# A change to a kernel

A Trainium2 kernel in raw Bass. Each change is traced through the code before it is run; then its result is given, and at the end why.

## The inputs

From the reference program:

~~~python
D_MODEL = 1024
BATCH = 1
SEQ = 1024
DEPTH = 1
DEC_BATCH = 8
DEC_SEQ = 4
PAST_LEN = 2048
PAGE_SIZE = 128
NORM_EPS = 1e-6
SSD_D_INNER = D_MODEL
SSD_HEAD_DIM = 64
SSD_N_HEADS = SSD_D_INNER // SSD_HEAD_DIM
SSD_N_GROUPS = 4
SSD_D_STATE = 128
SSD_CONV = 4
SSD_CHUNK = 128
SSD_CONV_DIM = SSD_D_INNER + 2 * SSD_N_GROUPS * SSD_D_STATE
ATT_WINDOWS = (128, 512, 2048)
ATT_DILATIONS = (1, 4, 16)
ATT_N_GROUPS = 3
ATT_HEADS = 8
ATT_HEAD_DIM = 64
ATT_WIDTH = ATT_HEADS * ATT_HEAD_DIM
ROPE_DIM = ATT_HEAD_DIM // 4
ROPE_THETA = 500000.0
MEM_LEN = 256
MEM_HEADS = 4
MEM_HEAD_DIM = 128
MEM_WIDTH = MEM_HEADS * MEM_HEAD_DIM
N_BRANCHES = 3
IN_SIZES = (SSD_D_INNER, SSD_CONV_DIM, SSD_N_HEADS, ATT_N_GROUPS * 3 * ATT_WIDTH, ATT_WIDTH, MEM_WIDTH, MEM_WIDTH, N_BRANCHES * D_MODEL)
D_IN_PROJ = sum(IN_SIZES)
NEG_INF = -1e30
kernel_name = 'hybrid_ssd_dilated_attn_decoder_step'
~~~

The reference program's inputs, by name, type and shape:

~~~text
x_prompt: float32 [1, 1024, 1024]
x_sample: float32 [8, 4, 1024]
mem_prompt: float32 [1, 256, 1024]
cache_win128_kv: float32 [8, 128, 2, 8, 64]
cache_win512_kv: float32 [8, 512, 2, 8, 64]
cache_win2048_kv: float32 [8, 2048, 2, 8, 64]
cache_mem_kv: float32 [8, 256, 2, 4, 128]
state_conv: float32 [8, 3, 2048]
state_ssm: float32 [8, 16, 64, 128]
norm_in_w: float32 [1024]
w_in: float32 [1024, 12304]
conv_w: float32 [4, 2048]
conv_b: float32 [2048]
dt_bias: float32 [16]
a_log: float32 [16]
d_skip: float32 [16]
ssd_norm_w: float32 [1024]
mem_norm_w: float32 [1024]
w_mem_kv: float32 [1024, 1024]
w_br_ssd: float32 [1024, 1024]
w_br_att: float32 [512, 1024]
w_br_mem: float32 [512, 1024]
w_out: float32 [1024, 1024]
norm_f_w: float32 [1024]
~~~

## The kernel

This version passes the check below. Parts that the changes do not touch are left out, as marked.

~~~python
from contextlib import ExitStack
import numpy as np
import concourse.bass as bass
from concourse import mybir
F32 = mybir.dt.float32
F32R = mybir.dt.float32r
ALU = mybir.AluOpType
ACT = mybir.ActivationFunctionType
AX = mybir.AxisListType.X
P = 128
D = 1024
KT8 = D // P
SEQ = 1024
NB = SEQ // P
BS, TS = 8, 4
NS = BS * TS
TOK = SEQ + NS
MEM = 256
HEADS, HD = 8, 64
AW = HEADS * HD
MH, MD = 4, 128
GROUPS = ((128, 1), (512, 4), (2048, 16))
NG = len(GROUPS)
SH, SP, SG, SN = 16, 64, 4, 128
CONV = 4
CD = D + 2 * SG * SN
C_Z, C_XBC, C_DT = 0, D, D + CD
C_QKV = C_DT + SH
C_ZATT = C_QKV + NG * 3 * AW
C_QMEM = C_ZATT + AW
C_ZMEM = C_QMEM + MH * MD
C_GATE = C_ZMEM + MH * MD
EPS = 1e-6
CW = 256
THIRD = TOK // 3
OROW = AW + 2 * HEADS
HROW = OROW // 2
HH = HEADS // 2
NFT = 48
FT_XBC, FT_GATE, FT_QMEM, FT_ZMEM = 0, 16, 40, 44
# ... lines 41 to 86 left out
CONST, CONST_AT = constants()
NCONST = CONST.shape[1]
NAMES = ['x_prompt', 'x_sample', 'mem_prompt', 'cache_win128_kv', 'cache_win512_kv', 'cache_win2048_kv',
         'cache_mem_kv', 'state_conv', 'state_ssm', 'norm_in_w', 'w_in', 'conv_w', 'conv_b', 'dt_bias', 'a_log',
         'd_skip', 'ssd_norm_w', 'mem_norm_w', 'w_mem_kv', 'w_br_ssd', 'w_br_att', 'w_br_mem', 'w_out', 'norm_f_w']
N_MEM_FILL, N_TAIL_FILL, N_SAMPLE_FILL = 8, 2, 8
PASSES = ((1, 4),)
PASS_AT = {1: 0}
def plan():
    chunks, sched = [], []
    def chunk(kind, detail, src, col):
        chunks.append((kind, detail, src, col))
        return len(chunks) - 1
# ... lines 100 to 105 left out
    fill_src += [("z", i, "w_in", C_Z + CW * i) for i in range(4)]
    fill_src += [("feat", FT_GATE + 2 * i, "w_in", C_GATE + CW * i) for i in list(range(4, 12)) + list(range(4))]
    def project(n):
        kind = chunks[n][0]
# ... lines 110 to 113 left out
        elif kind == "feat":
            steps = [("feat", n, f, j) for f in range(2) for j in range(3)]
            if chunks[n][1] < FT_GATE:
                steps = steps[:4] + [("silu", n, 0)] + steps[4:] + [("silu", n, 1)]
        else:
# ... lines 119 to 121 left out
    def unit(*u):
        units.append(u)
        return len(units) - 1
    def beside(todo, fillers):
        steps = []
        for n in fillers:
            steps += [[s] for s in project(n) + [("split", n)]]
        return around(todo, steps)
    def heads_steps(qkv):
        steps, waiting = [], []
        for n in qkv:
            kind = chunks[n][0]
            for t in range(NB + 1):
                now = [waiting.pop(0)] if len(waiting) >= 3 or (kind == "v" and waiting) else []
                steps.append(now + [("tok", n, t)])
                if kind != "v" and t < NB:
                    waiting.append(("turn", n, t))
            steps.append([("split", n)])
        return steps
    def around(todo, steps):
        groups = []
        for i in range(len(todo) + 1):
            cur, old = todo[i:i + 1], todo[i - 1:i] if i else []
            groups.append([("scores", a) for a in cur] + [("ptrans", a) for a in old])
            groups.append([("softmax", a) for a in cur])
            groups.append([("pv", a) for a in old])
        return spread(groups, steps)
    def spread(groups, steps):
        out, done = [], 0
        for i, g in enumerate(groups):
            out += g
            upto = len(steps) * (i + 1) // len(groups)
            for step in steps[done:upto]:
                out += step
            done = upto
        return out
# ... lines 158 to 173 left out
    def take(k):
        got = []
        for _ in range(k):
            if fill_src:
                got.append(chunk(*fill_src.pop(0)))
        return got
# ... lines 180 to 195 left out
    def gate_steps(k):
        steps = []
        for n in take(k):
            steps += [[s] for s in project(n) + [("split", n)]]
        return steps
# ... lines 201 to 208 left out
    for n, x in enumerate(sets):
        group.append(("skey", n))
        weight += 1 if x[3] is not None else (TS if x[0] == "att" else 2)
        if weight >= 4:
            side.append(group)
# ... lines 214 to 257 left out
def build_program(nc, io, outs):
# ... lines 259 to 304 left out
    for s in feats:
        feat_no.setdefault((s[1], s[2]), len(feat_no))
    is_conv = {k: chunks[k[0]][1] < FT_GATE for k in feat_no}
    conv_no = {}
    for k in feat_no:
# ... lines 310 to 318 left out
    def half_free(g, h):
        return n_mem if g == 0 else first_att[g - 1, h] + NB
# ... lines 321 to 329 left out
    def place_of(u, k):
        return (k - sum(u >= at for at in perm_at.values()) % 2) % KT8
    with ExitStack() as ctx:
        def sem(name):
            return ctx.enter_context(nc.semaphore(name))
        def sb(stack, name, shape, dt=F32):
            return stack.enter_context(nc.sbuf_tensor(name, shape, dt))
        def dram(name, shape):
            return nc.dram_tensor(name, shape, F32, kind="Internal").ap()
        featT = dram("feat_T", [NFT, P, TOK])
        zrow = dram("z_rows", [TOK, D])
        zarow = dram("z_att_rows", [TOK, AW])
# ... lines 342 to 344 left out
        tailT = dram("tail_T", [16, P, 35])
        accT = dram("acc_T", [KT8, P, TOK])
        bank = [ctx.enter_context(nc.psum_tensor(f"bank{i}", [P, 512], F32)) for i in range(8)]
        con = sb(ctx, "con", [P, NCONST])
        def table(name):
            a, b = CONST_AT[name]
            return con[:, a:b]
# ... lines 352 to 407 left out
        QT = sb(area, "QT", [P, 4, SEQ])
        KTt = sb(area, "KT", [P, 4, SEQ])
        V = sb(area, "V", [P, NB, AW])
# ... lines 411 to 419 left out
        NRING = 6
# ... lines 421 to 452 left out
        yBl = sb(area, "y_s_lo", [P, KT8, TOK], F32R)
        gate2 = sb(area, "gate2", [P, TOK])
        acc2 = sb(area, "acc2", [P, TOK])
        yraw2 = sb(area, "yraw2", [P, TOK])
        acc1 = sb(area, "acc1", [P, TOK])
# ... lines 458 to 520 left out
        def wsrc(n):
            _, _, src, col = chunks[n]
            if src == "att+mem":
                halves = [io["w_br_att"][:, col:col + CW], io["w_br_mem"][:, col:col + CW]]
            else:
                halves = [io[src][512 * i:512 * i + 512, col:col + CW] for i in range(2)]
            return [a.rearrange("(k p) n -> p k n", p=P) for a in halves]
        def token_cols(buf, k, g, b):
            if g == 2 and PASSES[PASS_AT.get(2, 0)][1] == 4:
                lo = 2 * P * (b % 4) + b // 4
                return buf[:, k, lo:lo + 2 * P - 1:2]
            return buf[:, k, P * b:P * b + P]
        def kv_rows(g, b, kv, c0, n):
            out = outs[2 + g].rearrange("a t s h d -> (a t) s (h d)")[:, kv, c0:c0 + n]
            if g == 0:
                return [(0, P, out)] if b == NB - 1 else []
            if g == 1:
                return [(0, P, out.rearrange("(i r) c -> r i c", r=4)[b // 2])] if b % 2 else []
            return [(0, P, out.rearrange("(i r) c -> r i c", r=8)[b])]
        def perm_pairs(i, buf, spare):
            at = range(KT8) if i % 2 == 0 else range(KT8 - 1, -1, -1)
            steps = [(buf[:, a, :], buf[:, b, :].bitcast(F32)) for a, b in zip(at, at[1:])]
            return steps + [(buf[:, at[-1], :], spare)]
        def perm_from(i):
            return 0 if i % 2 == 0 else KT8 - 1
        def perm_out(i, dst):
            old, new = PASSES[i]
            if old == 4 and new == 8:
                return dst[:, 0:SEQ].rearrange("p (e r n) -> p r e n", e=2, r=4)
            return dst[:, 0:SEQ].rearrange("p (r n) -> p r n", r=new if old == 1 else SEQ // old)
        def perm_in(i, src):
            old, new = PASSES[i]
            if old == 4 and new == 8:
                return src[:, 0:SEQ].rearrange("p (r n e) -> p r e n", e=2, r=4)
            return src[:, 0:SEQ].rearrange("p (n r) -> p r n", r=new if old == 1 else SEQ // old)
# ... lines 556 to 568 left out
        def feat_done_stores(k):
            return 16 * (k // 2)
        n_qz = 2 * MH
        def qz_stored(eng):
            for j in range(2):
                eng.wait_ge(s_fst[j], 16 * n_qz // 2)
        def kept(ft):
            return qmem[:, ft - FT_QMEM, :] if ft < FT_ZMEM else zmem[:, ft - FT_ZMEM, :]
        def norm_src(i):
            if i < 2:
                return io["mem_prompt"].rearrange("a (n p) d -> (a n) p d", p=P)[i], P
            if i < 10:
                return io["x_prompt"].rearrange("a (n p) d -> (a n) p d", p=P)[i - 2], P
            return io["x_sample"].rearrange("b t d -> (b t) d"), NS
        def norm_dst(i, hi, q):
            ks = slice(4 * q, 4 * q + 4)
            if i < 2:
                return (memTh if hi else memTl)[:, ks, P * i:P * i + P]
            n = P if i < 10 else NS
            return (hTh if hi else hTl)[:, ks, P * (i - 2):P * (i - 2) + n]
        def keys(a):
            u = units[a]
            if u[0] == "mem":
                return 2, None, 0
            _, g, b, _ = u
            if g == 2:
                return 1, "two", b
            if b == 0 or (g == 1 and b % 2 == 0):
                return 1, "diag", b
            return 2, "prev", b - 1
# ... lines 599 to 643 left out
        s_eb = sem("s_eb")
        s_ec = sem("s_ec")
        s_gs = sem("s_gs")
        s_eld = [sem(f"s_eld{i}") for i in range(2)]
        s_en = sem("s_en")
        s_eo = sem("s_eo")
        s_es = sem("s_es")
        s_est = [sem(f"s_est{i}") for i in range(2)]
        s_et = sem("s_et")
        s_fs = sem("s_fs")
        s_fst8 = sem("s_fst8")
        s_ft = sem("s_ft")
        s_g1 = sem("s_g1")
        s_kv = [sem(f"s_kv{i}") for i in range(6)]
        s_m = sem("s_m")
        s_mgd = sem("s_mgd")
        s_mge = sem("s_mge")
        s_mgl = [sem(f"s_mgl{i}") for i in range(2)]
        s_mgm = sem("s_mgm")
        s_mgs = [sem(f"s_mgs{i}") for i in range(2)]
        s_mgt = sem("s_mgt")
        s_mgx = sem("s_mgx")
        s_mh = sem("s_mh")
        s_ml = sem("s_ml")
        s_par = sem("s_par")
        s_p1 = sem("s_p1")
        s_p1st = [sem(f"s_p1st{i}") for i in range(2)]
        s_pjv = sem("s_pjv")
        s_s0 = sem("s_s0")
        s_s0a = sem("s_s0a")
        s_s0p = sem("s_s0p")
        s_sa = sem("s_sa")
        s_sb1 = sem("s_sb1")
        s_sb2 = sem("s_sb2")
        s_sc5 = sem("s_sc5")
        s_sc6 = sem("s_sc6")
        s_skA = sem("s_skA")
        s_qsh = sem("s_qsh")
        s_qsl = sem("s_qsl")
        s_qb = sem("s_qb")
        s_km = sem("s_km")
        s_kr = sem("s_kr")
        s_od = sem("s_od")
        s_oT = sem("s_oT")
        s_skD = sem("s_skD")
        s_sks = sem("s_sks")
        s_skt = sem("s_skt")
        s_sm = sem("s_sm")
        s_sn = sem("s_sn")
        s_snc = sem("s_snc")
        s_snp = sem("s_snp")
        s_so = sem("s_so")
        s_sost = sem("s_sost")
        s_sp = sem("s_sp")
        s_spz = sem("s_spz")
        s_sqc = sem("s_sqc")
        s_sqt = sem("s_sqt")
        s_sv = sem("s_sv")
        s_sx = sem("s_sx")
        s_szt = sem("s_szt")
        s_tl = sem("s_tl")
# ... lines 705 to 737 left out
        def fraw_of(c):
            return fraw_a if c % 2 == 0 else fraw_b
        def kv_loads(i):
            return 16 * len(range(i, 2 * len(sets), NRING))
        def odiag(j):
            return turned_rows[:, AW * j:AW * j + AW]
        def prev_slot(b):
            return yst[:, :, :] if b % 2 else xflat[:, D:2 * D].rearrange("p (i n) -> p i n", i=8)
        def btb(b):
            return (Lflat if b % 2 == 0 else xflat)[0:NS, 512:1024]
        def sprev(b):
            return state if b % 2 == 0 else xdt
        def snew(b):
            return (Lflat[:, D:2 * D] if b % 2 == 0 else yo[:, :]).rearrange("p (i n) -> p i n", i=8)
        def ya_slot(k):
            return (yraw, acc1, acc0)[k % 3][:, :]
        def acc_of(ft):
            return acc0 if ft in (0, 2, 4) else acc1
        raw_gates = [chunks[s[1]][1] + s[2] for s in sched[sched.index(("ssd_dA",)):] if s[0] == "feat" and s[3] == 2]
        gate_no, n_sig = {}, 0
        for ft in range(KT8):
            n_sig += sum(FT_GATE + 8 * (i + 1) + ft in raw_gates for i in range(2))
            gate_no["p1", ft] = n_sig
        for ft in range(KT8):
            n_sig += FT_GATE + ft in raw_gates
            gate_no["p2", ft] = n_sig
        yb_at = (0, 1, 2, 0, 1, 2, 0, 0)
        acc_use = [sum((f in (0, 2, 4)) == (ft in (0, 2, 4)) for f in range(ft)) for ft in range(KT8)]
        n_acc = (3, 5)
        def yb_slot(k):
            return (yraw2, gate2, acc2)[yb_at[k]][:, :]
        def yst_of(c):
            return yst if c < NB else yst2
        def Lm_of(c, q):
            if c < NB:
                return Lm[:, 4 * q:4 * q + 4, :]
            return Lflat[0:NS, P * q:P * q + P].rearrange("p (h n) -> p h n", h=4)
        def D_of(c, q):
            m = P if c < NB else NS
            return bank[3 + q % 2][0:m, 0:4 * m].rearrange("p (h n) -> p h n", h=4)
# ... lines 778 to 781 left out
        def wait_row_stores(eng, s):
            for i in range(4):
                eng.wait_ge(s_row[i], 16 * stored_before[slots_before[s]][i])
            for i in range(2):
                eng.wait_ge(s_ost[i], 16 * o_stores_before[-1][i])
        def wait_part1_stores(eng):
            eng.wait_ge(s_vst, 16 * v_stores_total)
            for i in range(4):
                eng.wait_ge(s_row[i], 16 * stored_before[-1][i])
            for i in range(2):
                eng.wait_ge(s_fst[i], feat_done_stores(stored_feats["sout", 2] - 2 + 1 - i))
                eng.wait_ge(s_ost[i], 16 * o_stores_before[-1][i])
            for i in range(2):
                eng.wait_ge(s_tail[i], 16 * 16)
        def gates_stored(eng):
            for i in range(2):
                eng.wait_ge(s_fst[i], 16 * ((len(feat_no) - i + 1) // 2))
        def merge_free(eng):
            eng.wait_ge(s_pv, len(units))
        def late_free(eng):
            eng.wait_ge(s_sost, 32)
            eng.wait_ge(s_sv, len(sets))
        def last_free(eng):
            eng.wait_ge(s_tls, 16 * 9)
            for i in range(2):
                eng.wait_ge(s_est[i], 16 * BS // 2)
        block = ctx.enter_context(nc.Block())
        @block.sync
        def _(sp):
            def load_prev(b):
                src = io["state_ssm"][b].rearrange("h p n -> (h p) n").rearrange("(i q) n -> q i n", q=P)
                sp.dma_start(prev_slot(b), src).then_inc(s_eld[b % 2], 16)
            for s in sched:
# ... lines 815 to 846 left out
                elif s[0] == "sprep":
                    g = s[1]
                    if g == 0:
# ... lines 850 to 854 left out
                        for h in range(MH):
                            sp.dma_start(mq[:, h, :], featT[FT_QMEM + h, :, SEQ:]).then_inc(s_spz, 16)
                            sp.dma_start(mzs[:, h, :], featT[FT_ZMEM + h, :, SEQ:]).then_inc(s_spz, 16)
                        sp.dma_start(zas[0:NS, :], zarow[SEQ:]).then_inc(s_spz, 16)
                    else:
# ... lines 860 to 887 left out
                elif s[0] == "yal":
                    k = s[1]
                    if k == 0:
                        late_free(sp)
                    if k >= 3:
                        sp.wait_ge(s_yal, k - 2)
                    sp.dma_start(ya_slot(k), yT[8 + k]).then_inc(s_kv[k % 3], 16)
                    if k == 7:
                        gates_stored(sp)
                        for i in range(2):
                            sp.dma_start(gate1[:, i, :], featT[FT_GATE + 8 * (i + 1)]).then_inc(s_g1, 16)
                elif s[0] == "yb":
                    k = s[1]
                    if k == 0:
                        last_free(sp)
                        for i in range(2):
                            sp.wait_ge(s_yst[i], 16 * (5 - i))
                    if yb_at[k] in yb_at[:k]:
                        old = max(x for x in range(k) if yb_at[x] == yb_at[k])
                        sp.wait_ge(s_yal, KT8 + old + 1)
                    sp.dma_start(yb_slot(k), yT[k]).then_inc(s_kv[yb_at[k]], 16)
                elif s[0] == "p1" and s[3] == 0 and s[4] == 0:
                    ft = chunks[s[1]][1] + s[2]
                    if ft == 0:
                        continue
                    sp.wait_ge(s_p1, ft)
                    for i in range(2):
                        sp.dma_start(gate1[:, i, :], featT[FT_GATE + 8 * (i + 1) + ft]).then_inc(s_g1, 16)
                elif s[0] == "p2" and s[3] == 0:
                    ft = chunks[s[1]][1] + s[2]
                    if ft == 0:
                        sp.wait_ge(s_yal, KT8 + 6)
                        for i in range(2):
                            sp.wait_ge(s_p1st[i], 16 * n_acc[i])
                    else:
                        sp.wait_ge(s_m, 3 * ft)
                    sp.dma_start(gate2[:, :], featT[FT_GATE + ft]).then_inc(s_g1, 16)
                    sp.dma_start(acc2[:, :], accT[ft]).then_inc(s_g1, 16)
                elif s == ("ssd", 0, 0) or s[0] == "ssd" and s[2] == 3 and s[1] < NB:
                    c = s[1] + 1 if s[2] else 0
                    if c == 0:
                        late_free(sp)
                    else:
                        sp.wait_ge(s_do, c)
                    if c < NB:
                        sp.dma_start(xc[:, :, :], featT[0:16, :, P * c:P * c + P].rearrange("f p n -> p f n")).then_inc(s_xc, 16)
                    else:
                        sp.dma_start(xcs, featT[0:16, :, SEQ:].rearrange("f p n -> p f n")).then_inc(s_xc, 16)
                        load_prev(0)
                    if c == 0:
                        sp.dma_start(zt[:, :], zrow[0:P]).then_inc(s_zt, 16)
                elif s[0] == "ssd" and s[2] == 4 and s[1] < NB:
                    c = s[1] + 1
                    sp.wait_ge(s_dyd, c)
                    m = P if c < NB else NS
                    sp.dma_start(zt[0:m, :], zrow[P * c:P * c + m]).then_inc(s_zt, 16)
                elif s == ("ssd", NB, 0):
                    for i in range(2):
                        sp.wait_ge(s_yst[i], 16 * 4)
                    load_prev(1)
                elif s[0] == "ssd_sb" and s[1] + 2 < BS:
                    sp.wait_ge(s_en, s[1] + 1)
                    load_prev(s[1] + 2)
                elif s[0] == "tail":
                    late_free(sp)
                    sp.dma_start(tails, tailT.rearrange("f p n -> p f n")).then_inc(s_tl, 16)
                elif s[0] == "out":
                    _, n, t = s
# ... lines 956 to 966 left out
        def _(pool):
# ... lines 968 to 975 left out
            for s in sched:
                if s[0] == "tok":
# ... lines 978 to 989 left out
                    else:
                        c = slot_of[s]
                        if not slot_stores[c]:
                            continue
                        if kind in ("q", "k"):
# ... lines 995 to 1018 left out
                elif s[0] == "feat" and s[3] == 2:
# ... lines 1020 to 1028 left out
                    elif ft >= FT_QMEM:
                        pool.dma_start(featT[ft, :, SEQ:], kept(ft)[:, SEQ:]).then_inc(s_fst[k % 2], 16)
                    else:
                        pool.dma_start(featT[ft], fstage[:, k % 2, :]).then_inc(s_fst[k % 2], 16)
                elif s[0] == "silu":
                    k = feat_no[(s[1], s[2])]
                    pool.wait_ge(s_silu, conv_no[(s[1], s[2])] + 1)
                    pool.dma_start(featT[chunks[s[1]][1] + s[2]], fstage[:, k % 2, :]).then_inc(s_fst[k % 2], 16)
                elif s[0] == "pv":
                    a = s[1]
# ... lines 1039 to 1066 left out
                elif s[0] == "p1" and s[3] == 1 and s[4] == 2:
                    ft = chunks[s[1]][1] + s[2]
                    pool.wait_ge(s_p1, ft + 1)
                    pool.dma_start(accT[ft], acc_of(ft)[:, :]).then_inc(s_p1st[ft not in (0, 2, 4)], 16)
                elif s[0] == "ssd" and s[2] == 0:
                    c = s[1]
# ... lines 1073 to 1121 left out
            for i in range(2):
                pool.wait_ge(s_p1st[i], 16 * n_acc[i])
            pool.wait_ge(s_y, 16 * (NB + 1))
        @block.scalar
        def _(act):
            nchain = [0]
            def link(ins):
                nchain[0] += 1
                ins.then_inc(s_act, 1)
                act.wait_ge(s_act, nchain[0])
            def split_hi(n):
                act.wait_ge(s_w, 32 * (n + 1))
                if n >= 2:
                    act.wait_ge(s_pj, chunk_end[n - 2])
                act.activation(w_hi[:, n % 2, :, :], w_raw[:, :, :], ACT.Copy).then_inc(s_whi, 1)
            for s in sched:
# ... lines 1138 to 1334 left out
                elif s[0] == "yb":
# ... lines 1336 to 1338 left out
                    if k == 6:
                        act.wait_ge(s_p1st[0], 16 * n_acc[0])
                    act.activation(yBh[:, k, :], yb_slot(k), ACT.Copy).then_inc(s_yah, 1)
                elif s[0] == "ssd":
                    _, c, q = s
                    m = P if c < NB else NS
                    if q == 0:
                        act.wait_ge(s_dt, c + 1)
                        if c == 0:
                            act.wait_ge(s_tlt, 1)
                        else:
                            act.wait_ge(s_dyd, c)
                            act.wait_ge(s_ds, 2 * c)
                        act.activation(xtok[0:m, 0:512], bank[3][0:m, :], ACT.Copy)
                        act.activation(xtok[0:m, 512:D], bank[4][0:m, :], ACT.Copy).then_inc(s_dxt, 1)
                        act.wait_ge(s_db, c + 1)
                        act.activation(btok[0:m, :], bank[5][0:m, :], ACT.Copy).then_inc(s_dbt, 1)
                    elif q in (1, 2):
                        for qq in (2 * q - 2, 2 * q - 1):
                            act.wait_ge(s_ddf, 4 * c + qq + 1)
                            l = Lm_of(c, qq)
                            act.activation(l, l, ACT.Exp).then_inc(s_dL, 1)
                    elif q == 5:
                        act.wait_ge(s_dyd, c + 1)
                        act.activation(yo[0:m, :], yy[0:m, :], ACT.Square, accum_out=small[0:m, 32 + c:33 + c]).then_inc(s_sq, 1)
                        act.wait_ge(s_var, n_norm + c + 1)
                        act.activation(small[0:m, 32 + c:33 + c], small[0:m, 32 + c:33 + c], ACT.Sqrt).then_inc(s_rstd, 1)
                    elif q == 6:
                        act.wait_ge(s_xt, n_norm + c + 1)
                        if c >= 1:
                            act.wait_ge(s_yst[(c - 1) % 2], 16 * ((c - 1) // 2 + 1))
                        for i in range(2):
                            ins = act.activation(yst_of(c)[:, 4 * i:4 * i + 4, 0:m],
                                                 bank[3 + i][:, :].rearrange("p (k n) -> p k n", k=4)[:, :, 0:m], ACT.Copy)
                        ins.then_inc(s_dys, 1)
                elif s[0] == "ssd_state":
                    act.wait_ge(s_ft, 1)
                    for i in range(2):
                        act.activation(Lflat[:, 512 * i:512 * i + 512], bank[3 + i][:, :], ACT.Copy).then_inc(s_fs, 1)
                elif s[0] == "ssd_sb":
                    b = s[1]
                    act.wait_ge(s_et, b + 1)
                    if b >= 2:
                        act.wait_ge(s_eo, b - 1)
                    act.activation(sprev(b)[:, 0:512], bank[3][:, :], ACT.Copy)
                    act.activation(sprev(b)[:, 512:D], bank[4][:, :], ACT.Copy).then_inc(s_ec, 1)
                elif s[0] == "ssd_st":
                    act.wait_ge(s_eo, BS)
                    act.activation(yoT[:, :, :], bank[7][:, 0:KT8 * NS].rearrange("p (i n) -> p i n", i=KT8), ACT.Copy).then_inc(s_ec, 1)
                elif s[0] == "p1" and s[3] == 0 and s[4] == 0:
                    ft = chunks[s[1]][1] + s[2]
                    act.wait_ge(s_g1, 32 * (ft + 1))
                    for i in range(2):
                        if FT_GATE + 8 * (i + 1) + ft in raw_gates:
                            act.activation(gate1[:, i, :], gate1[:, i, :], ACT.Sigmoid).then_inc(s_gs, 1)
                elif s[0] == "tail":
                    late_free(act)
                    act.wait_ge(s_tlt, 1)
                    for i in range(4):
                        act.activation(Lflat[0:35, 512 * i:512 * i + 512], bank[3 + i][0:35, :], ACT.Copy).then_inc(s_tle, 1)
                elif s[0] == "p2":
                    _, n, f, j = s
                    ft = chunks[n][1] + f
                    x = 3 * ft + j
                    if j == 0 and FT_GATE + ft in raw_gates:
                        act.wait_ge(s_g1, 32 * KT8 + 32 * (ft + 1))
                        act.activation(gate2[:, :], gate2[:, :], ACT.Sigmoid).then_inc(s_gs, 1)
                    act.wait_ge(s_m, x + 1)
                    act.activation(mTh[:, ft, THIRD * j:THIRD * j + THIRD], yraw2[:, THIRD * j:THIRD * j + THIRD], ACT.Copy).then_inc(s_mh, 1)
                elif s[0] == "out" and chunks[s[1]][1] == 3:
                    t = s[2]
                    m = P if t < NB else NS
                    act.wait_ge(s_pjv, first_out + out_no[s] + 1)
                    if t:
                        act.wait_ge(s_sq, n_norm + NB + 1 + t)
                    act.activation(osq[0:m, :], orows[0:m, t, :], ACT.Square, accum_out=small[0:m, 44 + t:45 + t]).then_inc(s_sq, 1)
                    act.wait_ge(s_var, n_norm + NB + 1 + t + 1)
                    act.activation(small[0:m, 44 + t:45 + t], small[0:m, 44 + t:45 + t], ACT.Sqrt).then_inc(s_rstd, 1)
        @block.vector
        def _(dve):
            nchain = [0]
            def link(ins):
                nchain[0] += 1
                ins.then_inc(s_dve, 1)
                dve.wait_ge(s_dve, nchain[0])
            def split_lo(n):
                dve.wait_ge(s_whi, n + 1)
                dve.tensor_tensor(w_lo[:, n % 2, :, :], w_raw[:, :, :], w_hi[:, n % 2, :, :].bitcast(F32),
                                  ALU.subtract).then_inc(s_wlo, 1)
            where = [(g, tok) for n in range(n_att) for _, g, tok in key_prods[n]]
            def sum_heads(x):
                g, tok = where[x]
                dve.wait_ge(s_km, x + 1)
                dve.tensor_reduce(sT[:, g, 8 * tok:8 * tok + 8], prod[:, x % 2, :].rearrange("p (h d) -> p h d", h=HEADS),
                                  AX, ALU.add).then_inc(s_kr, 1)
            link(dve.memset(fraw_a[:, 0:3], 0.0))
            link(dve.memset(dtv[:, P:], 0.0))
            dve.wait_ge(s_const, 32)
            for s in sched:
# ... lines 1438 to 1725 left out
                    for half in range(2):
                        ns = slice(16 * half, 16 * half + 16)
                        dve.tensor_tensor(ysam[:, 0, :, ns], o[:, 0, half], zT[:, :, ns], ALU.mult)
                        ins = dve.tensor_tensor(ysam[:, 1, :, ns], o[:, 1, half], mzs[:, :, ns], ALU.mult)
                    ins.then_inc(s_so, 1)
                elif s[0] == "ssd_setup":
                    late_free(dve)
                    dve.wait_ge(s_s0a, 1)
                    dve.wait_ge(s_dte, 2)
                    bc = lambda i: hrow[:, i, :].unsqueeze(1).broadcast_to([P, 9, SH])
                    v3 = lambda i: sc[:, i, :].rearrange("p (c h) -> p c h", h=SH)
                    link(dve.tensor_tensor(v3(8), dtv[:, :].rearrange("p (c h) -> p c h", h=SH), bc(0), ALU.add))
                    link(dve.tensor_scalar(sc[:, 7, :], sc[:, 8, :], -1.0, None, ALU.mult))
                    dve.tensor_tensor(sc[:, 7, :], sc[:, 7, :], sc[:, 8, :], ALU.max).then_inc(s_s0, 1)
                    dve.wait_ge(s_s0a, 2)
                    dve.tensor_scalar(sc[:, 7, :], sc[:, 9, :], 1.0, None, ALU.add).then_inc(s_s0, 1)
                    dve.wait_ge(s_s0, 2)
                    link(dve.tensor_scalar(sc[:, 5, :], sc[:, 7, :], -1.0, None, ALU.add))
                    link(dve.tensor_tensor(sc[:, 5, :], sc[:, 9, :], sc[:, 5, :], ALU.subtract))
                    link(dve.reciprocal(sc[:, 6, :], sc[:, 7, :]))
                    link(dve.tensor_tensor(sc[:, 5, :], sc[:, 5, :], sc[:, 6, :], ALU.mult))
                    dve.wait_ge(s_s0a, 3)
                    link(dve.tensor_tensor(sc[:, 5, :], sc[:, 5, :], sc[:, 4, :], ALU.add))
                    link(dve.scalar_tensor_tensor(sc[:, 0, :], sc[:, 8, :], 0.0, sc[:, 5, :], ALU.max, ALU.add))
                    link(dve.tensor_tensor(v3(1), v3(0), bc(1), ALU.mult))
                    link(dve.tensor_scalar(sc[:, 1, :], sc[:, 1, :], -1.0, None, ALU.mult))
                    link(dve.tensor_copy(yo[0:NS, :].rearrange("p (h d) -> p h d", h=SH),
                                         sc[0:NS, 1, P:].unsqueeze(2).broadcast_to([NS, SH, SP])))
                    dve.memset(state[:, :], 0.0).then_inc(s_s0, 1)
                elif s[0] == "ssd_dA":
                    dve.wait_ge(s_s0p, 1)
                    dve.tensor_copy(sc[:, 2, 0:P], bank[6][:, 0:P])
                    dve.tensor_copy(sc[0:NS, 2, P:], bank[6][0:NS, P:144])
                    dve.tensor_copy(sc[:, 5, 0:P], bank[6][:, 256:384])
                    dve.tensor_copy(sc[0:NS, 5, P:], bank[6][0:NS, 384:400])
                    link(dve.tensor_copy(cdraw, bank[7][:, 0:64]))
                    dve.tensor_tensor(sc[:, 4, 0:P], sc[:, 5, 0:P], sc[:, 2, 0:P], ALU.subtract)
                    dve.tensor_tensor(sc[0:NS, 4, P:], sc[0:NS, 5, P:], sc[0:NS, 2, P:], ALU.subtract).then_inc(s_s0, 1)
                    dve.wait_ge(s_s0a, 4)
                    dve.tensor_tensor(sc[:, 6, 0:P], sc[:, 0, 0:P], sc[:, 4, 0:P], ALU.mult)
                    link(dve.tensor_tensor(sc[0:NS, 6, P:], sc[0:NS, 0, P:], sc[0:NS, 4, P:], ALU.mult))
                elif s[0] == "ya":
                    k = s[1]
                    dve.wait_ge(s_yah, k + 1)
                    dve.tensor_tensor(yAl[:, k, :], ya_slot(k), yAh[:, k, :].bitcast(F32), ALU.subtract).then_inc(s_yal, 1)
                elif s[0] == "yb":
                    k = s[1]
                    dve.wait_ge(s_yah, KT8 + k + 1)
                    dve.tensor_tensor(yBl[:, k, :], yb_slot(k), yBh[:, k, :].bitcast(F32), ALU.subtract).then_inc(s_yal, 1)
                elif s[0] == "p1":
                    _, n, f, br, j = s
                    ft = chunks[n][1] + f
                    u = proj[s]
                    cols = slice(THIRD * j, THIRD * j + THIRD)
                    dve.wait_ge(s_pj, u + 1)
                    dve.wait_ge(s_g1, 32 * (ft + 1))
                    if gate_no["p1", ft]:
                        dve.wait_ge(s_gs, gate_no["p1", ft])
                    acc1 = acc_of(ft)
                    psum = bank[u % 3][:, 0:THIRD]
                    if br == 0:
                        if acc_use[ft] and j == 0:
                            dve.wait_ge(s_p1st[ft not in (0, 2, 4)], 16 * acc_use[ft])
                        elif j == 0:
                            dve.wait_ge(s_yal, KT8)
                        dve.tensor_tensor(acc1[:, cols], psum, gate1[:, 0, cols], ALU.mult).then_inc(s_pjv, 1)
                    else:
                        dve.tensor_tensor(gate1[:, 1, cols], psum, gate1[:, 1, cols], ALU.mult).then_inc(s_pjv, 1)
                        dve.wait_ge(s_pjv, u - n_act_proj + 1)
                        ins = dve.tensor_tensor(acc1[:, cols], acc1[:, cols], gate1[:, 1, cols], ALU.add)
                        if j == 2:
                            ins.then_inc(s_p1, 1)
                            dve.wait_ge(s_p1, ft + 1)
                elif s[0] == "p2":
                    _, n, f, j = s
                    ft = chunks[n][1] + f
                    u = proj[s]
                    x = 3 * ft + j
                    cols = slice(THIRD * j, THIRD * j + THIRD)
                    dve.wait_ge(s_pj, u + 1)
                    dve.wait_ge(s_g1, 32 * KT8 + 32 * (ft + 1))
                    dve.wait_ge(s_gs, gate_no["p2", ft])
                    if x >= 3:
                        dve.wait_ge(s_ml, x - 2)
                    dve.tensor_tensor(yraw2[:, cols], bank[u % 3][:, 0:THIRD], gate2[:, cols], ALU.mult).then_inc(s_pjv, 1)
                    dve.wait_ge(s_pjv, u - n_act_proj + 1)
                    dve.tensor_tensor(yraw2[:, cols], yraw2[:, cols], acc2[:, cols], ALU.add).then_inc(s_m, 1)
                    dve.wait_ge(s_mh, x + 1)
                    ins = dve.tensor_tensor(mTl[:, ft, cols], yraw2[:, cols], mTh[:, ft, cols].bitcast(F32), ALU.subtract).then_inc(s_ml, 1)
                elif s[0] == "ssd":
                    _, c, q = s
                    m = P if c < NB else NS
                    h0 = SH * c
                    per_head = lambda k: sc[0:m, k, h0:h0 + SH].unsqueeze(2).broadcast_to([m, SH, SP])
                    heads = lambda t: t[0:m, :].rearrange("p (h d) -> p h d", h=SH)
                    if q == 0:
                        dve.wait_ge(s_db, c + 1)
                        if c >= 1:
                            dve.wait_ge(s_dM, 4 * c)
                        up = (table("upper") if c < NB else table("upper_s"))[0:m, 0:m]
                        dve.tensor_tensor(CBm[0:m, :, 0:m], bank[6][0:m, 0:4 * m].rearrange("p (g n) -> p g n", g=SG),
                                          up.unsqueeze(1).broadcast_to([m, SG, m]), ALU.mult).then_inc(s_dcb, 1)
                        dve.wait_ge(s_dxt, c + 1)
                        if c >= 1:
                            dve.wait_ge(s_dy, c)
                            if c < NB:
                                dve.wait_ge(s_ds, 2 * c)
                        dve.tensor_tensor(heads(xdt), heads(xtok), per_head(0), ALU.mult)
                        if c == NB:
                            dve.wait_ge(s_ds, 2 * NB)
                        dve.tensor_tensor(heads(xdec), heads(xtok), per_head(6), ALU.mult).then_inc(s_dxd, 1)
# ... lines 1837 to 1883 left out
                        def next_state(i):
                            if i == 0:
                                dve.wait_ge(s_pool, 2 * c + 2)
                            dve.wait_ge(s_ds, 2 * c + i + 1)
                            dve.tensor_tensor(state[:, 512 * i:512 * i + 512], state[:, 512 * i:512 * i + 512],
                                              bank[6][:, :], ALU.add).then_inc(s_dsn, 1)
# ... lines 1890 to 1938 left out
        def _(pe):
            ident = table("ident")
            pe.wait_ge(s_const, 32)
            def bank_free(u):
                if u >= 3:
                    pe.wait_ge(s_pjev, u - 2)
            def three(out, xh, xl, wh, wl, nk, signal=None):
                for k in range(nk):
                    pe.matmul(out, xh(k), wh(k), start=(k == 0), stop=False)
                    pe.matmul(out, xh(k), wl(k), start=False, stop=False)
                    ins = pe.matmul(out, xl(k), wh(k), start=False, stop=(k == nk - 1))
                return ins
            def perm_done(i):
                pe.wait_ge(s_prmh, KT8 * (i + 1))
                pe.wait_ge(s_prml, KT8 * (i + 1))
            def sample_off(b):
                pe.wait_ge(s_ec, b + 1)
                for i in range(8):
                    ins = pe.matmul(bank[7][:, NS * i + TS * b:NS * i + TS * b + TS], sprev(b)[:, P * i:P * i + P],
                                    xcs[:, 12 + i // 2, TS * b:TS * b + TS], start=True, stop=True)
                ins.then_inc(s_eo, 1)
            started = set()
            for s in sched:
# ... lines 1962 to 1994 left out
                elif s[0] in ("tok", "feat"):
                    n = s[1]
                    slot = n % 2
                    u = proj[s]
                    if n not in started:
                        started.add(n)
                        pe.wait_ge(s_wlo, n + 1)
# ... lines 2002 to 2213 left out
                        p = pT[:, half, r0:r0 + 32] if g == 0 else pTm[:, g - 1, b, t, :]
                        ins = pe.matmul(out[r0:r0 + 32, :], p, kvring[:, q % NRING, :], start=False, stop=final, skip_group_check=True)
                    else:
                        ins = pe.matmul(bank[5 + half][r0:r0 + 32, :], mP[:, g, b, :], kvring[:, q % NRING, :], start=first, stop=final,
                                        skip_group_check=True)
                    ins.then_inc(s_sv, 1)
                elif s[0] == "sout":
                    if s[1] == 0:
                        for i in range(4):
                            ins = pe.transpose(bank[7][:, 256 + NS * i:256 + NS * i + NS], zas[0:NS, P * i:P * i + P], ident[0:NS, 0:NS])
                        ins.then_inc(s_szt, 1)
                        continue
                    half = s[1] - 1
                    for j, name in enumerate(("tok_att", "tok_mem")):
                        pe.wait_ge(s_od, 2 * half + j + 1)
                        for i in range(4):
                            c0 = 128 * j + 64 * half + 16 * i
                            ins = pe.matmul(bank[7][:, c0:c0 + 16], odiag(j)[:, P * i:P * i + P], table(name), start=True, stop=True)
                        ins.then_inc(s_oT, 1)
                elif s[0] == "ssd_dA":
                    pe.wait_ge(s_s0, 3)
                    pe.wait_ge(s_tle, 4)
                    pe.wait_ge(s_so, 1)
                    dA = sc[:, 1, :]
                    pe.matmul(bank[6][:, 0:P], table("upper"), dA[:, 0:P], start=True, stop=True)
                    pe.matmul(bank[6][0:NS, P:144], table("upper_s")[0:NS, :], dA[0:NS, P:], start=True, stop=True)
                    pe.matmul(bank[6][:, 256:384], table("ones"), dA[:, 0:P], start=True, stop=True)
                    pe.matmul(bank[6][0:NS, 384:400], table("same_s")[0:NS, :], dA[0:NS, P:], start=True, stop=True)
                    for i in range(8):
                        ins = pe.matmul(bank[7][:, 8 * i:8 * i + 8], yo[0:NS, P * i:P * i + P], table("same_b")[0:NS, :], start=True, stop=True)
                    ins.then_inc(s_s0p, 1)
                elif s[0] in ("p1", "p2", "out"):
                    n = s[1]
                    slot = n % 2
                    u = proj[s]
                    if n not in started:
                        started.add(n)
                        pe.wait_ge(s_wlo, n + 1)
                    if s[0] == "p1" and u == n_act_proj:
                        pe.wait_ge(s_yal, KT8)
                    if s[0] == "p2" and s[2:] == (0, 0) and chunks[n][1] == 0:
                        pe.wait_ge(s_yal, KT8 + KT8)
                        pe.wait_ge(s_tle, 4)
                    if s[0] == "out" and out_no[s] == 0:
                        pe.wait_ge(s_ml, 3 * KT8)
                    if u - 3 < n_act_proj:
                        pe.wait_ge(s_pjev, u - 2)
                    else:
                        pe.wait_ge(s_pjv, u - 2 - n_act_proj)
                    if s[0] == "out":
                        t = s[2]
                        m = P if t < NB else NS
                        c0 = P * t
                        ins = three(bank[u % 3][0:m, 0:CW], lambda k: mTh[:, k, c0:c0 + m], lambda k: mTl[:, k, c0:c0 + m],
                                    lambda k: w_hi[:, slot, k, :], lambda k: w_lo[:, slot, k, :], KT8)
                    else:
                        f, j = s[2], s[-1]
                        k0 = 4 * s[3] if s[0] == "p1" else 0
                        yh, yl = (yAh, yAl) if s[0] == "p1" else (yBh, yBl)
                        ins = three(bank[u % 3][:, 0:THIRD],
                                    lambda k: w_hi[:, slot, k0 + k, P * f:P * f + P], lambda k: w_lo[:, slot, k0 + k, P * f:P * f + P],
# ... lines 2275 to 2314 left out
                        def state_part(i):
                            if i == 0:
                                pe.wait_ge(s_dcb, c + 1)
                            else:
                                pe.wait_ge(s_dsn, 2 * c + 1)
                            for g in (2 * i, 2 * i + 1):
                                ins = pe.matmul(bank[6][:, 256 * (g % 2):256 * (g % 2) + 256], btok[:, P * g:P * g + P],
                                                xdec[:, 256 * g:256 * g + 256], start=True, stop=True)
                            ins.then_inc(s_ds, 1)
# ... lines 2324 to 2347 left out
                elif s[0] == "ssd_state":
                    pe.wait_ge(s_dsn, 2 * NB)
                    pe.wait_ge(s_dys, NB)
                    for i in range(8):
                        ins = pe.transpose(bank[3 + i // 4][:, P * (i % 4):P * (i % 4) + P], state[:, P * i:P * i + P], ident)
                    ins.then_inc(s_ft, 1)
                elif s[0] == "ssd_sb":
                    b = s[1]
# ... lines 2356 to 2387 left out
OUTS = [(1, SEQ, D), (BS, TS, D), (1, 128, 2, HEADS, HD), (1, 512, 2, HEADS, HD), (1, SEQ, 2, HEADS, HD),
        (1, MEM, 2, MH, MD), (1, CONV - 1, CD), (1, SH, SP, SN), (BS, TS, 2, HEADS, HD), (BS, TS, 2, HEADS, HD),
        (BS, TS, 2, HEADS, HD), (BS, CONV - 1, CD), (BS, SH, SP, SN)]
def kernel(**inputs):
    import concourse.bacc as bacc
    from concourse.bass_utils import run_bass_kernel_spmd
    nc = bacc.Bacc("TRN2", target_bir_lowering=False, num_devices=1)
    arrays = {f"in_{name}": np.ascontiguousarray(inputs[name]) for name in NAMES}
    arrays["in_const"] = CONST
    io = {name[3:]: nc.dram_tensor(name, a.shape, mybir.dt.from_np(a.dtype), kind="ExternalInput").ap()
          for name, a in arrays.items()}
    outs = [nc.dram_tensor(f"out_{i}", shape, F32, kind="ExternalOutput").ap() for i, shape in enumerate(OUTS)]
    build_program(nc, io, outs)
    r = run_bass_kernel_spmd(nc, [arrays], core_ids=[0])
    return tuple(r.results[0][f"out_{i}"] for i in range(len(OUTS)))
~~~

## The check

Each version is built for the chip and then run in the instruction-level simulator with its race detector on. The run must end, and the outputs must be finite and agree with the reference within bounds. A version can fail by a data race, a semaphore race, a deadlock, NaN or inf, wrong values, a read of memory that it has not written, or a refusal by the build. The simulator fills memory that was never written with NaN and refuses most reads of bytes that still belong to an earlier tile.

## Change 1, to the kernel above

~~~diff
--- before.py
+++ after.py
@@ -671,7 +671,7 @@
         s_pjv = sem("s_pjv")
         s_s0 = sem("s_s0")
         s_s0a = sem("s_s0a")
-        s_s0p = sem("s_s0p")
+        s_g2 = sem("s_g2")
         s_sa = sem("s_sa")
         s_sb1 = sem("s_sb1")
         s_sb2 = sem("s_sb2")
@@ -917,12 +917,11 @@
                     ft = chunks[s[1]][1] + s[2]
                     if ft == 0:
                         sp.wait_ge(s_yal, KT8 + 6)
-                        for i in range(2):
-                            sp.wait_ge(s_p1st[i], 16 * n_acc[i])
                     else:
                         sp.wait_ge(s_m, 3 * ft)
-                    sp.dma_start(gate2[:, :], featT[FT_GATE + ft]).then_inc(s_g1, 16)
-                    sp.dma_start(acc2[:, :], accT[ft]).then_inc(s_g1, 16)
+                    sp.wait_ge(s_p1st[ft not in (0, 2, 4)], 16 * (acc_use[ft] + 1))
+                    sp.dma_start(gate2[:, :], featT[FT_GATE + ft]).then_inc(s_g2, 16)
+                    sp.dma_start(acc2[:, :], accT[ft]).then_inc(s_g2, 16)
                 elif s == ("ssd", 0, 0) or s[0] == "ssd" and s[2] == 3 and s[1] < NB:
                     c = s[1] + 1 if s[2] else 0
                     if c == 0:
@@ -1372,7 +1371,7 @@
                                                  bank[3 + i][:, :].rearrange("p (k n) -> p k n", k=4)[:, :, 0:m], ACT.Copy)
                         ins.then_inc(s_dys, 1)
                 elif s[0] == "ssd_state":
-                    act.wait_ge(s_ft, 1)
+                    act.wait_ge(s_ft, 2)
                     for i in range(2):
                         act.activation(Lflat[:, 512 * i:512 * i + 512], bank[3 + i][:, :], ACT.Copy).then_inc(s_fs, 1)
                 elif s[0] == "ssd_sb":
@@ -1401,7 +1400,7 @@
                     ft = chunks[n][1] + f
                     x = 3 * ft + j
                     if j == 0 and FT_GATE + ft in raw_gates:
-                        act.wait_ge(s_g1, 32 * KT8 + 32 * (ft + 1))
+                        act.wait_ge(s_g2, 32 * (ft + 1))
                         act.activation(gate2[:, :], gate2[:, :], ACT.Sigmoid).then_inc(s_gs, 1)
                     act.wait_ge(s_m, x + 1)
                     act.activation(mTh[:, ft, THIRD * j:THIRD * j + THIRD], yraw2[:, THIRD * j:THIRD * j + THIRD], ACT.Copy).then_inc(s_mh, 1)
@@ -1753,7 +1752,7 @@
                                          sc[0:NS, 1, P:].unsqueeze(2).broadcast_to([NS, SH, SP])))
                     dve.memset(state[:, :], 0.0).then_inc(s_s0, 1)
                 elif s[0] == "ssd_dA":
-                    dve.wait_ge(s_s0p, 1)
+                    dve.wait_ge(s_ft, 1)
                     dve.tensor_copy(sc[:, 2, 0:P], bank[6][:, 0:P])
                     dve.tensor_copy(sc[0:NS, 2, P:], bank[6][0:NS, P:144])
                     dve.tensor_copy(sc[:, 5, 0:P], bank[6][:, 256:384])
@@ -1803,7 +1802,7 @@
                     x = 3 * ft + j
                     cols = slice(THIRD * j, THIRD * j + THIRD)
                     dve.wait_ge(s_pj, u + 1)
-                    dve.wait_ge(s_g1, 32 * KT8 + 32 * (ft + 1))
+                    dve.wait_ge(s_g2, 32 * (ft + 1))
                     dve.wait_ge(s_gs, gate_no["p2", ft])
                     if x >= 3:
                         dve.wait_ge(s_ml, x - 2)
@@ -2241,7 +2240,7 @@
                     pe.matmul(bank[6][0:NS, 384:400], table("same_s")[0:NS, :], dA[0:NS, P:], start=True, stop=True)
                     for i in range(8):
                         ins = pe.matmul(bank[7][:, 8 * i:8 * i + 8], yo[0:NS, P * i:P * i + P], table("same_b")[0:NS, :], start=True, stop=True)
-                    ins.then_inc(s_s0p, 1)
+                    ins.then_inc(s_ft, 1)
                 elif s[0] in ("p1", "p2", "out"):
                     n = s[1]
                     slot = n % 2
~~~

### Trace

1. The hunks, in order.
 - Semaphore declarations: `s_s0p` goes and `s_g2` arrives, so the count is unchanged.
 - SP `p2` load: the two full waits on `s_p1st` at ft 0 go. Each ft gains `s_p1st[ft not in (0, 2, 4)] >= 16 * (acc_use[ft] + 1)`. The loads of `gate2` and `acc2` now increment `s_g2`.
 - ACT `ssd_state`: the `s_ft` threshold goes from 1 to 2, before reads of banks 3 and 4.
 - ACT `p2`: the sigmoid of `gate2` waits on `s_g2 >= 32 * (ft + 1)`.
 - DVE `ssd_dA`: waits on `s_ft >= 1` instead of `s_s0p >= 1`, before reads of banks 6 and 7.
 - DVE `p2`: waits on `s_g2 >= 32 * (ft + 1)`.
 - PE `ssd_dA`: the last matmul increments `s_ft`.

2. Can `s_ft` serve two events? PE increments it on the last bank 7 matmul of `ssd_dA` (value 1) and on the eighth transpose of `ssd_state` (value 2). The second is preceded by `pe.wait_ge(s_dsn, 2 * NB)`, which is 16. Those 16 increments come from DVE's `next_state`, two per chunk for chunks 0 to 7, and they use the decay data that DVE prepares after `ssd_dA`. DVE has therefore passed its wait for 1 before value 2 can exist. Only PE increments the semaphore in the printed lines, and the Trainium skill's tensor engine page states that matmuls start and complete in program order. Value 1 means exactly that the `ssd_dA` products are done.

3. Does ACT at `ssd_state` still wait for the transposes? At value 1 banks 3 and 4 are not yet turned, so the old threshold would have let it run early. The new threshold 2 is reached only by `ins.then_inc(s_ft, 1)` after i = 7. ACT's later `s_fs` increments are unchanged. This closes on the changed number itself. No printed line still names `s_s0p`; left-out lines of the engine bodies cannot be searched.

4. Do the `s_g1` counts survive the split? For `p1`, two DMAs per ft give 32 each. ft 0 is loaded at `yal` k = 7 and ft 1 to 7 at their `p1` steps, so the totals are 32, 64, ..., 256. Waits are `32 * (ft + 1)`, at most 256, and nothing printed waits beyond that now. For `p2`, `s_g2` counts 32 at ft 0, 128 at ft 3 and 256 at ft 7, matching both waits. Both DVE and ACT were moved to the new semaphore.

5. Can increments of neighbouring `s_g2` loads mix? Load ft ≥ 1 is issued after `s_m >= 3 * ft`. The third `s_m` increment of ft - 1 follows DVE's own wait for `s_g2 >= 32 * ft`, so the pair for ft - 1 has fully landed. ACT's sigmoid wait for ft - 1 passes before DVE's multiply, by `s_gs`, where that gate is raw. The two DMAs of one ft are waited together at the full 32, so a partial sum from one does not satisfy the wait.

6. Does the new `s_p1st` wait cover the row that is read? `acc_use` for ft 0 to 7: class 0 holds ft 0, 2, 4 with uses 0, 1, 2; class 1 holds ft 1, 3, 5, 6, 7 with uses 0, 1, 2, 3, 4. Thresholds are ft 0: sem 0 at 16; ft 1: sem 1 at 16; ft 2: sem 0 at 32; ft 3: sem 1 at 32; ft 4: sem 0 at 48; ft 5, 6, 7: sem 1 at 48, 64, 80. The totals agree with `n_acc = (3, 5)`, so none exceeds what is posted. The pool store of ft k is the (`acc_use[k]` + 1)-th on its semaphore.

7. Could a partial value from two stores in flight reach such a threshold? The Trainium skill's DMA page warns that two DMAs sharing one semaphore may fill each other's count. Here DVE, before the first write of ft to its accumulator, does `dve.wait_ge(s_p1st[...], 16 * acc_use[ft])`. For ft 6 that is 48, so stores 1, 3 and 5 have landed; the store of 6 is issued only after `s_p1 >= 7`. For ft 7 it is 64. For ft 2 it is 16. Stores on one semaphore never overlap, and each multiple of 16 names one store. The DRAM read of `accT[ft]` is ordered after its write.

8. What else did the removed waits protect? At ft 0 they ensured that stores 6 and 7 had also finished. The load destinations are `gate2` and `acc2`. Their previous users are `yb` k = 1, 4 and 2, 5 (from `yb_at`), and `sp.wait_ge(s_yal, KT8 + 6)` covers the DVE subtraction of k = 0 to 5. That subtraction follows ACT's copy through `s_yah`, so both readers are done. The same two buffers already received `yb` loads without any `s_p1st` wait, so the loads meet no accumulator store there.

9. Could something downstream write over `acc0` or `acc1` during a store? `yBh[:, 6]` is guarded by ACT's own `s_p1st[0] >= 48`, which stays; all class 0 stores are thus done. The store of ft 7 reads `acc1` and may be in flight when DVE writes `yraw2`, `mTl` and ACT writes `mTh`. `yraw2` and `acc1` are separate allocations from the same `area`, printed side by side. The placements of `mTh` and `mTl` are left out, so an overlap with `acc1` cannot be established or excluded. By `out`, DVE has passed ft 7, whose load waited for 80, so `orows` writes are later than every store.

10. Can SP stall? SP reaches the `p2` loads after the `p1` gate loads, whose last waits `s_p1 >= 7`. The stores depend on DVE and Pool, neither of which needs a `p2` load to finish `p1`. Each new wait is no stronger than the old full pair. There is no cycle. Gate rows in `featT` were covered by `gates_stored(sp)` earlier on the same queue.

11. Weighing: the two uses of `s_ft` are totally ordered, the `s_g2` counts match, and each `accT` row is read after its own store. The riskiest new access is the early `acc2` load of `accT[ft]`; the new `s_p1st` wait closes it, backed by DVE's `16 * acc_use[ft]` wait. What remains is the unseen placement of `mTh` and `mTl` against `acc1`, whose failure would be a data race. The forecast is a pass.

Verdict before the run: it passes the check (chance of passing: 84 in 100).

### Result

The version passed the check. It also gave the right result on a Trainium2 chip.

## Why change 1 passed

A near version failed with a semaphore race:

~~~text
SemaphoreRace: Activation (I-4008) waits for semaphore $182 s_g1 >= 256, which can be met by SP (I-777) (incremented it to 240), SP (I-778) (incremented it to 256) and also by SP (I-784) (incremented it to 272), SP (I-785) (incremented it to 288): on hardware the wait may pass after either.
~~~

From that version to this one (the hunks that bear on the fault; 3 others are left out):

~~~diff
--- before.py
+++ after.py
@@ -672,5 +672,5 @@
         s_s0 = sem("s_s0")
         s_s0a = sem("s_s0a")
-        s_s0p = sem("s_s0p")
+        s_g2 = sem("s_g2")
         s_sa = sem("s_sa")
         s_sb1 = sem("s_sb1")
@@ -921,6 +921,6 @@
                         sp.wait_ge(s_m, 3 * ft)
                     sp.wait_ge(s_p1st[ft not in (0, 2, 4)], 16 * (acc_use[ft] + 1))
-                    sp.dma_start(gate2[:, :], featT[FT_GATE + ft]).then_inc(s_g1, 16)
-                    sp.dma_start(acc2[:, :], accT[ft]).then_inc(s_g1, 16)
+                    sp.dma_start(gate2[:, :], featT[FT_GATE + ft]).then_inc(s_g2, 16)
+                    sp.dma_start(acc2[:, :], accT[ft]).then_inc(s_g2, 16)
                 elif s == ("ssd", 0, 0) or s[0] == "ssd" and s[2] == 3 and s[1] < NB:
                     c = s[1] + 1 if s[2] else 0
@@ -1401,5 +1401,5 @@
                     x = 3 * ft + j
                     if j == 0 and FT_GATE + ft in raw_gates:
-                        act.wait_ge(s_g1, 32 * KT8 + 32 * (ft + 1))
+                        act.wait_ge(s_g2, 32 * (ft + 1))
                         act.activation(gate2[:, :], gate2[:, :], ACT.Sigmoid).then_inc(s_gs, 1)
                     act.wait_ge(s_m, x + 1)
@@ -1803,5 +1803,5 @@
                     cols = slice(THIRD * j, THIRD * j + THIRD)
                     dve.wait_ge(s_pj, u + 1)
-                    dve.wait_ge(s_g1, 32 * KT8 + 32 * (ft + 1))
+                    dve.wait_ge(s_g2, 32 * (ft + 1))
                     dve.wait_ge(s_gs, gate_no["p2", ft])
                     if x >= 3:
~~~

The easiest place to break is the handover from `p1` to `p2`. SP's last `p1` load, for ft 7, needs `s_p1 >= 7` and brings `s_g1` to 256. The old pair of `s_p1st` waits, 48 and 80, also needed store 7. That store follows `s_p1 >= 8`, so DVE was past its `s_g1` wait for ft 7, and past ACT's too where that gate is raw.

The relaxed load for `p2` ft 0 needs only `s_yal >= 14` and `s_p1st[0] >= 16`. Neither printed threshold names ft 7 of `p1`, so these loads can be issued while ACT still stands at `s_g1 >= 256`.

The near version had this same relaxation but still counted on `s_g1`. The message shows the result: SP I-777 and I-778 bring it to 240 and 256, I-784 and I-785 to 272 and 288, and ACT's wait can be met by either pair. By those counts the pairs are likely the `gate1` loads of ft 7 and the `gate2` and `acc2` loads of ft 0.

Here `.then_inc(s_g2, 16)` and the waits `s_g2 >= 32 * (ft + 1)` leave `s_g1` ending at 256. Within `s_g2`, `sp.wait_ge(s_m, 3 * ft)` keeps the pairs apart. The rule behind the message, for DMA increments like these: one that a wait did not count must be ordered after the wait or after the increments that the wait counted. The skill's DMA page agrees for DMAs in flight that share a semaphore.

The trace in hindsight. The forecast was right. Steps 4 to 7 decided it: the split counts, the spacing of the `s_g2` pairs, and each `accT` row's own store before its load.

Step 8 asked what the removed waits protected and answered for stores and buffers only. It missed that they also held the `p2` increments behind the ft 7 waits on `s_g1`, which is why `s_g2` is needed. Step 4 supplies the closing fact, nothing beyond 256, without naming that risk.

Step 9 rested on left-out placements of `mTh` and `mTl`. The simulator pass settles that doubt for the checked run; on the chip only a right result was reported.

To carry over. When a wait before a DMA load is relaxed, check whether it also kept that load's increments behind earlier waits on the same semaphore; if so, and if nothing orders them after the increments that those waits count, the load needs its own semaphore or another ordering.
